# A change to a kernel

A Trainium2 kernel in raw Bass. Each change is traced through the code before it is run; then its result is given, and at the end why.

## The inputs

From the reference program:

~~~python
D_MODEL = 1024
BATCH = 1
SEQ = 512
DEPTH = 2
HEAD_DIM = 64
BLOCK = 128
A_HEADS = 8
A_KV = 2
WINDOW = 128
B_HEADS = 8
B_KV = 2
GRID_W = 64
C_WIDTH = 512
C_GROUPS = 4
C_GROUP_DIM = C_WIDTH // C_GROUPS
CHUNK = 128
N_BRANCH = 3
BRANCH_WIDTH = 512
ROPE_THETA = 10000.0
MEM_LEN = 256
X_HEADS = 4
X_HEAD_DIM = 128
X_WIDTH = X_HEADS * X_HEAD_DIM
D_FF = 2816
CONV_W = 3
ALPHA = (2 * DEPTH) ** 0.25
BETA = (8 * DEPTH) ** -0.25
LN_EPS = 1e-5
RMS_EPS = 1e-6
A_Q_W = A_HEADS * HEAD_DIM
A_KV_W = A_KV * HEAD_DIM
B_Q_W = B_HEADS * HEAD_DIM
B_KV_W = B_KV * HEAD_DIM
IN_SIZES = (A_Q_W, A_KV_W, A_KV_W, B_Q_W, B_KV_W, B_KV_W, 2 * C_WIDTH, N_BRANCH * D_MODEL)
D_IN = sum(IN_SIZES)
EPS = 1e-6
D_FF_2 = 4 * D_MODEL
N_EVEN = (DEPTH + 1) // 2
N_ODD = DEPTH // 2
BLOCK_Q = 128
REL_BUCKETS = 32
REL_MAX_DIST = 128
N_BIAS_HEADS = 8
SSD_D_INNER = D_MODEL
SSD_HEAD_DIM = 64
SSD_HEADS = SSD_D_INNER // SSD_HEAD_DIM
SSD_GROUPS = 4
SSD_STATE = 128
SSD_CONV = 4
RET_HEADS = 4
def setup_inputs(seed=0):
    out = dict(first_inputs(seed))
    for name, value in second_inputs(seed + 1).items():
        if name != "x":
            out[name + "_2"] = value
    return out
def setup_inputs(seed=0):
    import zlib
    import numpy as np
    out = dict(_drawn_inputs(seed))
    spreads = {}
    factors = {'b_gate': 4.392,
     'a_sink': 24.671,
     'b_q_gain': 8.0,
     'b_k_gain': 8.0,
     'c_ln_g': 8.0,
     'c_ln_b': 8.0,
     'c_bs': 8.0,
     'f_conv_b': 4.881,
     'e_conv_b_2': 5.837,
     'e_D_2': 16.477,
     'o_sinks_2': 8.0}
    for name, (base, spread) in spreads.items():
        noise = np.random.default_rng([zlib.crc32(name.encode()), seed]).standard_normal(out[name].shape)
        drawn = base * np.exp(spread * noise) if base else spread * noise
        out[name] = jnp.asarray(drawn.astype(out[name].dtype))
    for name, factor in factors.items():
        out[name] = (out[name] * factor).astype(out[name].dtype)
    return out
~~~

## The kernel

This version passes the check below. Parts that the changes do not touch are left out, as marked.

~~~python
from contextlib import ExitStack
import math
import numpy as np
import concourse.bass as bass
from concourse import mybir
ALU = mybir.AluOpType
ACT = mybir.ActivationFunctionType
AX = mybir.AxisListType.X
F32 = mybir.dt.float32
F32R = mybir.dt.float32r
ds = bass.ds
P = 128
S = 512
D = 1024
KD = D // P
NB = S // P
DEPTH = 2
D_IN = 5632
GATE0 = 2560
D_FF = 2816
MEM = 256
ALPHA = (2 * DEPTH) ** 0.25
# ... lines 23 to 25 left out
WMAX = 8
WRING = 4
HRING = 2
# ... lines 29 to 35 stand in the diff
         "pair": (i[:, None] // 64 == i[None] // 64) / 64.0, "tri": (i[:, None] <= i[None]) * 1.0, "flip": np.eye(P)[::-1]}
    for name, half in (("rotA", 32), ("rotB", 16), ("rotC", 64)):
        m = np.zeros((P, P))
        for o in range(P):
            if o % (2 * half) < half:
                m[o + half, o] = -1.0
            else:
                m[o - half, o] = 1.0
# ... lines 44 to 49 stand in the diff
    def table(d, parts, where):
        half = d // 2
        inv = f(10000.0) ** (-np.arange(half, dtype=np.float32) * f(2.0 / d))
        ang = np.stack([where(p) * inv[p % d % half] for p in range(parts)]).astype(np.float32)
        return np.cos(ang).astype(f), np.sin(ang).astype(f)
    row, col = np.floor(pos / 64).astype(f), (pos % 64).astype(f)
# ... lines 56 to 87 left out
def build(nc, a, out, bias_dram):
    ctx = ExitStack()
    with ctx:
        def sb(name, shape, dt=F32):
            return ctx.enter_context(nc.sbuf_tensor(name, shape, dt))
        W32 = sb("w_raw", [P, WRING, WMAX * P])
        WH = sb("w_high", [P, HRING, WMAX * P], F32R)
        WL = sb("w_low", [P, HRING, WMAX * P], F32R)
        X = sb("x_t", [P, KD, S])
        XH = sb("x_high", [P, KD, S], F32R)
        XL = sb("x_low", [P, KD, S], F32R)
        T = sb("tiles", [P, TT, S])
        R = sb("split_tiles", [P, RT, S], F32R)
        MAT = sb("mats", [P, len(CONSTS), P])
        M = {n: MAT[:, i, :] for i, n in enumerate(CONSTS)}
        mask = sb("mask", [P, 3 * P])
        diag = sb("diag", [P, P])
        zero = sb("zero", [P, 1])
# ... lines 106 to 111 stand in the diff
        Q = ctx.enter_context(nc.psum_tensor("scores", [P, 4, S], F32))
        O = ctx.enter_context(nc.psum_tensor("outs", [P, 2, S], F32))
# ... lines 114 to 116 left out
        sem = {n: ctx.enter_context(nc.semaphore(n)) for n in names}
        w_landed = [ctx.enter_context(nc.semaphore(f"w_landed{i}")) for i in range(WRING)]
        for i, s_ in enumerate(w_landed):
            sem[f"w_landed{i}"] = s_
        class Engine:
            def __init__(self, kind, eng, waits):
                self.kind, self.eng = kind, eng
                self.ticks = {n: 0 for n in names}
                self.landed = [0] * WRING
                self.raw_free = [None] * WRING
# ... lines 127 to 132 stand in the diff
            def tick(self, name, by=1):
                self.ticks[name] += by
                return self.ticks[name]
        def pick(src, idx):
            return src[:, idx:idx + 1, :]
        def fetch(me, w, n, cols):
            s = me.loads % WRING
            me.loads += 1
            me.landed[s] += 16
            if me.sp:
                if me.raw_free[s] is not None:
                    me.sp.wait_ge(sem[me.raw_free[s][0]], me.raw_free[s][1])
                me.sp.dma_start(W32[:, s, 0:n].rearrange("p (k n) -> p k n", n=cols), w).then_inc(w_landed[s], 16)
            return s, me.landed[s]
        def unit(me, w, K, src, bank, cols=P, N=S, ready=None, begin=True, end=True):
# ... lines 148 to 157 left out
                    me.pool.wait_ge(sem["unit_done"], done - HRING)
                me.pool.tensor_copy(WH[:, h, 0:n], W32[:, s, 0:n]).then_inc(sem["pool_done"], 1)
                me.pool.wait_ge(sem["pool_done"], me.seen("pool_done"))
                me.pool.tensor_tensor(WL[:, h, 0:n], W32[:, s, 0:n], WH[:, h, 0:n].bitcast(F32),
                                      ALU.subtract).then_inc(sem["w_split"], 1)
            if me.pe:
                me.pe.wait_ge(sem["w_split"], split)
# ... lines 165 to 167 left out
                for k in range(K):
                    hi, lo = src(k)
                    wh = WH[:, h, k * cols:(k + 1) * cols]
                    wl = WL[:, h, k * cols:(k + 1) * cols]
                    if ready is not None:
                        me.pe.wait_ge(sem["dve_step"], ready[k])
                    me.pe.matmul(o, wh, hi, start=begin and k == 0, stop=False)
                    me.pe.matmul(o, wh, lo, start=False, stop=False)
# ... lines 176 to 181 stand in the diff
            return unit(me, w[:, first:K, :], K - first, lambda k: src(first + k), bank, begin=False)
        def emptied(me, bank):
# ... lines 184 to 186 left out
        def gemm(me, w, K, count, src, evac, N=S):
            for j in range(count):
                done = (unit if K <= KD else long_unit)(me, w(j), K, src, j % 2, **({} if N == S else dict(N=N)))
                if me.dve:
                    me.dve.wait_ge(sem["unit_done"], done)
                    evac(j, G[:, j % 2, 0:N])
                emptied(me, j % 2)
        def wcols(w, lead, k0, K, c0, cols=P):
            v = w if lead is None else w[ds(lead, 1)].rearrange("a r c -> (a r) c") if not isinstance(lead, int) \
                else w[lead]
            v = v[k0:k0 + K * P, c0:c0 + cols] if isinstance(c0, int) else v[k0:k0 + K * P, ds(c0, cols)]
            return v.rearrange("(k p) n -> p k n", p=P)
        def xs(k):
            return XH[:, k, :], XL[:, k, :]
        def split_tiles(me, z, hi, lo):
            if me.kind == "dve":
                me.eng.sem_inc(sem["dve_to_act"], 1)
                me.eng.wait_ge(sem["act_to_dve"], me.seen("act_to_dve"))
                me.eng.tensor_tensor(lo, z, hi.bitcast(F32), ALU.subtract).then_inc(sem["dve_done"], 1)
                me.eng.wait_ge(sem["dve_done"], me.seen("dve_done"))
            if me.kind == "act":
                me.eng.wait_ge(sem["dve_to_act"], me.seen("dve_to_act"))
                me.eng.activation(hi, z, ACT.Copy).then_inc(sem["act_done"], 1)
                me.eng.wait_ge(sem["act_done"], me.seen("act_done"))
                me.eng.sem_inc(sem["act_to_dve"], 1)
        def mm(me, o, l, r, start=True, stop=True):
            return me.eng.matmul(o, l, r, start=start, stop=stop)
        def dve(me, name, *args, **kw):
            if me.kind == "dve":
                fn = {"tt": me.eng.tensor_tensor, "ts": me.eng.tensor_scalar, "stt": me.eng.scalar_tensor_tensor,
                      "cp": me.eng.tensor_copy, "rec": me.eng.reciprocal, "max": me.eng.reduce_max}[name]
                fn(*args, **kw).then_inc(sem["dve_done"], 1)
                me.dve.wait_ge(sem["dve_done"], me.seen("dve_done"))
# ... lines 220 to 227 left out
                me.dve.sem_inc(sem["dve_to_pe"], 1)
                me.dve.wait_ge(sem["pe_to_dve"], me.seen("pe_to_dve"))
            if me.pe:
                me.pe.wait_ge(sem["dve_to_pe"], me.seen("dve_to_pe"))
                calls().then_inc(sem["pe_to_dve"], 1)
# ... lines 233 to 246 left out
        def norm(me, z, dst, g, b=None, sq=None, center=True, eps=1e-5, n=KD, ratio=1.0, parts=None):
# ... lines 248 to 268 left out
                last.then_inc(sem["pe_to_dve"], 1)
            if me.kind == "dve":
                me.eng.wait_ge(sem["pe_to_dve"], me.seen("pe_to_dve"))
# ... lines 272 to 299 left out
                    me.dve.sem_inc(sem["dve_to_pe"], 1)
                    me.dve.wait_ge(sem["pe_to_dve"], me.seen("pe_to_dve"))
                if me.pe:
                    me.pe.wait_ge(sem["dve_to_pe"], me.seen("dve_to_pe"))
                    mm(me, Q[:, 0, :], M[rot], t[:, k, :]).then_inc(sem["pe_to_dve"], 1)
# ... lines 305 to 311 left out
        def to_natural(me, src, dst, nb=NB):
            def calls():
                for c in range(nb):
                    last = me.eng.transpose(Q[:, 0, c * P:(c + 1) * P], src[:, c * P:(c + 1) * P], M["ident"])
                return last
            if me.dve:
                me.dve.sem_inc(sem["dve_to_pe"], 1)
                me.dve.wait_ge(sem["pe_to_dve"], me.seen("pe_to_dve"))
            if me.pe:
                me.pe.wait_ge(sem["dve_to_pe"], me.seen("dve_to_pe"))
                calls().then_inc(sem["pe_to_dve"], 1)
            if me.dve:
                me.dve.tensor_copy(dst,
                                   Q[:, 0, 0:nb * P].rearrange('p (c f) -> p c f', c=nb)).then_inc(sem["dve_done"], 1)
                me.dve.wait_ge(sem["dve_done"], me.seen("dve_done"))
        def softmax(me, maps, nk, scale, bias, pm, sink=None, nmap=4):
# ... lines 328 to 368 left out
        def turn(me, pm, pt, nkb, nmap=4):
# ... lines 370 to 375 left out
                me.dve.sem_inc(sem["dve_to_pe"], 1)
                me.dve.wait_ge(sem["pe_to_dve"], me.seen("pe_to_dve"))
            if me.pe:
                me.pe.wait_ge(sem["dve_to_pe"], me.seen("dve_to_pe"))
                calls().then_inc(sem["pe_to_dve"], 1)
# ... lines 381 to 383 left out
        def gqa(me, qt, kdup, vn, first, nk_of, bias_of, sink, dst_h, dst_l, blk, g, fill=None):
            k0, nk = nk_of
            pm, pt = first
            def scores():
                for m in range(4):
                    b = 64 * (m % 2)
                    last = mm(me, Q[:, m, 0:nk], qt[b:b + 64, 2 * g + m // 2, blk * P:(blk + 1) * P],
                              kdup[b:b + 64, g, k0:k0 + nk])
                return last
            if me.dve:
                me.dve.sem_inc(sem["dve_to_pe"], 1)
                me.dve.wait_ge(sem["pe_to_dve"], me.seen("pe_to_dve"))
            if me.pe:
                me.pe.wait_ge(sem["dve_to_pe"], me.seen("dve_to_pe"))
                scores().then_inc(sem["pe_to_dve"], 1)
# ... lines 399 to 404 left out
            def values():
                for odd in range(2):
                    for b in range(nk // P):
                        rhs = pt[:, b, :].rearrange("p (m q) -> p m q", m=4)[:, odd::2, :]
                        last = mm(me, O[64 * odd:64 * odd + 64, 0, 0:2 * P], vn[:, k0 // P + b, 64 * g:64 * g + 64],
                                  rhs, b == 0, b == nk // P - 1)
                return last
            if me.dve:
                me.dve.sem_inc(sem["dve_to_pe"], 1)
                me.dve.wait_ge(sem["pe_to_dve"], me.seen("pe_to_dve"))
            if me.pe:
                me.pe.wait_ge(sem["dve_to_pe"], me.seen("dve_to_pe"))
                values().then_inc(sem["pe_to_dve"], 1)
# ... lines 418 to 421 left out
        def load(me, *pairs):
            if me.kind == "dve":
                me.eng.sem_inc(sem["dve_to_sp"], 1)
                me.eng.wait_ge(sem["in_landed"], me.seen("in_landed", len(pairs)))
            if me.kind == "sp":
                me.eng.wait_ge(sem["dve_to_sp"], me.seen("dve_to_sp"))
                for dst, src in pairs:
                    with nc.allow_non_contiguous_dma(reason="small parameter columns"):
                        me.eng.dma_start(dst, src).then_inc(sem["in_landed"], 16)
# ... lines 431 to 441 left out
                me.dve.sem_inc(sem["dve_to_pe"], 1)
                me.dve.wait_ge(sem["pe_to_dve"], me.seen("pe_to_dve"))
            if me.pe:
                me.pe.wait_ge(sem["dve_to_pe"], me.seen("dve_to_pe"))
                calls().then_inc(sem["pe_to_dve"], 1)
# ... lines 447 to 449 left out
        PRM = []
# ... lines 451 to 469 left out
                    me.pe.wait_ge(sem["dve_step"], free)
# ... lines 471 to 475 left out
        def mod_out(me, l, i, read):
# ... lines 477 to 480 left out
                me.dve.tensor_copy(T[:, 2, 0:256], O[:, half, 0:256]).then_inc(sem["dve_step"], 1)
            if me.pe:
                me.pe.wait_ge(sem["dve_step"], kept)
                for h in range(2):
                    last = me.pe.transpose(Q[:, 0, h * P:(h + 1) * P], T[:, 2, h * P:(h + 1) * P], M["ident"])
                last.then_inc(sem["pe_step"], 1)
            if me.dve:
                me.dve.wait_ge(sem["pe_step"], turned)
                me.dve.tensor_copy(MD[:, n:n + 8].rearrange("p (j h) -> p h j", h=2),
                                   Q[:, 0, 0:256].rearrange("p (h c) -> p h c", h=2)[:, :, 0:P:32]
                                   ).then_inc(sem["dve_step"], 1)
            return made
        def ring(k):
            return R[:, k % 12, :], R[:, 12 + k % 12, :]
        def conv_ffn(me, l):
            c = PRM[l]
# ... lines 497 to 504 stand in the diff
                layer_params(me, l + 1, start)
            mul = {}
            high, low, gone = {}, {}, {}
# ... lines 508 to 524 left out
                        me.act.wait_ge(sem["dve_step"], mul[q - 2])
                    me.act.wait_ge(sem["unit_done"], done)
                    me.act.activation(acc, o, ACT.Identity, bias=c["f_conv_b"][:, tile:tile + 1],
                                      scale=kc[1]).then_inc(sem["act_step"], 1)
                left, right = me.tick("dve_step"), me.tick("dve_step")
                if me.dve:
                    me.dve.wait_ge(sem["act_step"], first)
                    me.dve.scalar_tensor_tensor(acc[:, 1:S], o[:, 0:S - 1], kc[0], acc[:, 1:S], ALU.mult,
                                                ALU.add).then_inc(sem["dve_step"], 1)
                    me.dve.wait_ge(sem["dve_step"], left)
                    me.dve.scalar_tensor_tensor(acc[:, 0:S - 1], o[:, 1:S], kc[2], acc[:, 0:S - 1], ALU.mult,
                                                ALU.add).then_inc(sem["dve_step"], 1)
                me.bank_freed[b] = ("dve_step", right)
                return right
            def gated(q, ready):
# ... lines 540 to 543 left out
                    me.act.wait_ge(sem["dve_step"], ready[0])
                    me.act.activation(ga, ga, ACT.Gelu).then_inc(sem["act_step"], 1)
                mul[q] = me.tick("dve_step")
                if me.dve:
                    me.dve.wait_ge(sem["act_step"], gelu)
                    me.dve.wait_ge(sem["dve_step"], ready[1])
                    me.dve.tensor_tensor(h, ga, gb, ALU.mult).then_inc(sem["dve_step"], 1)
                high[q] = me.tick("act_step")
                if me.act:
                    if q >= 12:
                        me.act.wait_ge(sem["unit_done"], gone[q - 12])
                    me.act.wait_ge(sem["dve_step"], mul[q])
                    me.act.activation(hi, h, ACT.Copy).then_inc(sem["act_step"], 1)
                low[q] = me.tick("dve_step")
                if me.dve:
                    me.dve.wait_ge(sem["act_step"], high[q])
                    me.dve.tensor_tensor(lo, h, hi.bitcast(F32), ALU.subtract).then_inc(sem["dve_step"], 1)
# ... lines 561 to 568 stand in the diff
            def down(first, last, scale):
                if me.pe:
                    me.pe.wait_ge(sem["dve_step"], low[last - 1])
                for j in range(KD):
                    make = unit if last - first <= KD else long_unit
                    done = make(me, wcols(a["f_w_down"], l, first * P, last - first, j * P), last - first,
                                lambda k: ring(first + k), j % 2)
                    extra()
# ... lines 577 to 596 stand in the diff
            me.params_in[l] = me.tick("params", 16 * (len(cols) + 8))
            me.tables_in[l] = me.tick("tables", 16 * 4)
            if me.sp:
                with nc.allow_non_contiguous_dma(reason="small parameter columns"):
                    if after is not None:
                        me.sp.wait_ge(sem["dve_step"], after)
# ... lines 603 to 605 left out
                                    .broadcast_to([P, S])).then_inc(sem["tables"], 16)
# ... lines 607 to 619 left out
        def mixer(me, l):
# ... lines 621 to 625 left out
            V, U = T[:, 16:20, :], T[:, 9:13, :]
# ... lines 627 to 631 left out
            if me.dve:
                me.dve.wait_ge(sem["params"], me.params_in[l])
                me.dve.wait_ge(sem["tables"], me.tables_in[l])
                me.dve.tensor_scalar(nsink, c["sink"], -1.0, None, ALU.mult).then_inc(sem["dve_step"], 1)
            if me.pe:
# ... lines 637 to 644 stand in the diff
                    me.act.activation(dst, G[:, bank, :], ACT.Gelu).then_inc(sem["act_step"], 1)
                me.bank_freed[bank] = ("act_step", made)
                return made
            def rope_in(bank, done, dst, cos, sin, tmp, gain, after):
                turned, kept = me.tick("dve_step"), me.tick("dve_step")
                if me.dve:
                    me.dve.wait_ge(sem["unit_done"], done)
                    if after is not None:
                        me.dve.wait_ge(sem["pe_step"], after)
                    if gain is None:
                        me.dve.tensor_tensor(tmp, G[:, bank, :], sin, ALU.mult).then_inc(sem["dve_step"], 1)
                        me.dve.tensor_tensor(dst, G[:, bank, :], cos, ALU.mult).then_inc(sem["dve_step"], 1)
                    else:
                        me.dve.scalar_tensor_tensor(tmp, G[:, bank, :], gain, sin, ALU.mult,
                                                    ALU.mult).then_inc(sem["dve_step"], 1)
                        me.dve.scalar_tensor_tensor(dst, G[:, bank, :], gain, cos, ALU.mult,
                                                    ALU.mult).then_inc(sem["dve_step"], 1)
                me.bank_freed[bank] = ("dve_step", kept)
                return turned, kept
            def rope_turn(rot, parts, dst, tmp, free, copied=None):
                turned, kept = parts
                ready = me.tick("pe_step")
                if me.pe:
                    me.pe.wait_ge(sem["dve_step"], max(turned, free))
                    if copied is not None:
                        me.pe.wait_ge(sem["act_step"], copied)
                    mm(me, O[:, 1, :], M[rot], tmp).then_inc(sem["pe_step"], 1)
                made = me.tick("dve_step")
                if me.dve:
                    me.dve.wait_ge(sem["dve_step"], kept)
# ... lines 675 to 681 stand in the diff
                dst = Aq[:, i, :] if i < 4 else T2[:, 2, :]
                parts[i] = rope_in(i % 2, done, dst, cosA, sinA, T2[:, i % 2, :], None, turned_at.get(i - 2))
            def a_turn(i):
                dst = Aq[:, i, :] if i < 4 else T2[:, 2, :]
# ... lines 686 to 689 left out
                me.pe.wait_ge(sem["act_step"], g_v[3])
# ... lines 691 to 1111 left out
            for s in range(34):
# ... lines 1113 to 1123 left out
                    inverse(s)
                if s >= 1:
# ... lines 1126 to 1134 stand in the diff
                done = branch_unit(1, d, d % 2)
                branch_in(1, d, done, d % 2)
                high, low = me.tick("act_step"), me.tick("dve_step")
                if me.act:
                    me.act.wait_ge(sem["unit_done"], pending[37])
                    me.act.wait_ge(sem["dve_step"], merged[d])
                    me.act.activation(XH[:, d, :], mg[:, d, :], ACT.Copy).then_inc(sem["act_step"], 1)
                if me.dve:
                    me.dve.wait_ge(sem["act_step"], high)
                    me.dve.tensor_tensor(XL[:, d, :], mg[:, d, :], XH[:, d, :].bitcast(F32),
                                         ALU.subtract).then_inc(sem["dve_step"], 1)
                made.append(low)
            for j in range(KD):
                done = unit(me, wcols(a["w_mix_out"], l, 0, KD, j * P), KD, xs, j % 2, ready=made if j == 0 else None)
# ... lines 1149 to 1220 stand in the diff
            if me.kind == "pe":
                me.eng.wait_ge(sem["dve_to_pe"], me.seen("dve_to_pe"))
        def handover(me, src):
            sync_pe(me)
            return src
# ... lines 1226 to 1262 left out
        cur = [None]
        def mlp(me, layer):
            w1, w2 = a["mlp_w1_2"][layer], a["mlp_w2_2"][layer]
            start = me.tick("dve_step")
            if me.dve:
                me.dve.sem_inc(sem["dve_step"], 1)
            if me.pe:
                me.pe.wait_ge(sem["dve_step"], start)
            if me.act:
                me.act.wait_ge(sem["dve_step"], start)
            squared, low, gone, added = {}, {}, {}, {}
            def relu2(q, b, done):
                r, h, (hi, lo) = T2[:, q % 4, :], T2[:, 4 + q % 2, :], ring(q)
                relu, high = me.tick("act_step"), me.tick("act_step")
# ... lines 1277 to 1657 left out
                        def scores():
                            for m in range(2):
                                last = mm(me, Q[:, m, 0:nk], q_[64 * m:64 * m + 64, blk * P:(blk + 1) * P],
                                          k_[64 * m:64 * m + 64, 0:nk])
                            return last
# ... lines 1663 to 1678 left out
                        def values():
                            for b in range(blk + 1):
                                last = mm(me, O[:, 0, blk * P:(blk + 1) * P], vn[:, b, :], pt[:, b, 0:P], b == 0,
                                          b == blk)
                            return last
# ... lines 1684 to 1733 left out
                    def scores():
                        for cs in range(NB):
                            last = mm(me, Q[:, cs, cs * P:S], T[:, B + 1, cs * P:(cs + 1) * P], T[:, B, cs * P:S])
                        return last
# ... lines 1738 to 1749 left out
                    def values():
                        for e in range(2):
                            for cs in range(NB):
                                last = mm(me, O[:, e, cs * P:S], vn[:, e, cs, :], E[:, cs, cs * P:S], cs == 0,
                                          cs == NB - 1)
                        return last
# ... lines 1756 to 1796 left out
        def sliding(me):
# ... lines 1798 to 1814 left out
            gemm(me, lambda j: a["o_w_out_2"][0][:, ds(j * P, P)]
                 .rearrange("(k p) n -> p k n", p=P), 12, KD, handover(me, lambda k: (R[:, k, :], R[:, 12 + k, :])),
# ... lines 1817 to 1822 stand in the diff
            diff(me)
            sandwich_out(me)
# ... lines 1825 to 1936 left out
~~~

## The check

Each version is built for the chip and then run in the instruction-level simulator with its race detector on. The run must end, and the outputs must be finite and agree with the reference within bounds. A version can fail by a data race, a semaphore race, a deadlock, NaN or inf, wrong values, a read of memory that it has not written, or a refusal by the build. The simulator fills memory that was never written with NaN and refuses most reads of bytes that still belong to an earlier tile.

## Change 1, to the kernel above

~~~diff
--- before.py
+++ after.py
@@ -29,7 +29,8 @@
 TT = 24
 RT = 24
 LAM_INIT = 0.8 - 0.6 * math.exp(0.0)
-CONSTS = ["ident", "ones", "mean", "pair", "rotA", "rotB", "rotC", "dup0", "dup1", "tri", "flip"]
+CONSTS = ["ident", "ones", "mean", "pair", "rotA", "rotB", "rotC", "dup0", "dup1", "tri", "flip",
+          "row0", "row1", "row2", "row3"]
 def constants():
     i = np.arange(P)
     c = {"ident": np.eye(P), "ones": np.ones((P, P)), "mean": np.full((P, P), 1.0 / D),
@@ -44,6 +45,8 @@
         c[name] = m
     for g in range(2):
         c[f"dup{g}"] = (i[:, None] == 64 * g + i[None] % 64) * 1.0
+    for q in range(4):
+        c[f"row{q}"] = np.repeat((i // 32 == q)[:, None] * 1.0, P, 1)
     mats = np.stack([c[n] for n in CONSTS], 1).astype(np.float32)
     pos = np.arange(S, dtype=np.float32)
     f = np.float32
@@ -106,6 +109,7 @@
         prm = sb("params", [P, 400])
         st = sb("stats", [P, 64])
         T2 = sb("work", [P, 8, S])
+        scale_rows = sb("scales", [P, P])
         MD = sb("modulations", [P, 96])
         c_wide = sb("c_columns", [P, KD, 32])
         G = ctx.enter_context(nc.psum_tensor("gemm", [P, 2, S], F32))
@@ -127,6 +131,7 @@
                 self.loads, self.units = 0, 0
                 self.bank_freed = [None, None]
                 self.params_in, self.tables_in = {}, {}
+                self.x_ready, self.x_done = None, 0
                 self.sp, self.pool, self.act, self.dve, self.pe = (eng if kind == k else None for k in
                                                                    ("sp", "pool", "act", "dve", "pe"))
                 self.seen = Seen([(n, 16 if "landed" in n or n == "out_stored" else 1) for n in waits])
@@ -176,6 +181,42 @@
                     mm = me.pe.matmul(o, wl, hi, start=False, stop=end and k == K - 1)
                 mm.then_inc(sem["unit_done"], 1)
             return done
+        def unit_pair(me, weights, K, src, ready):
+            slots, made = [], []
+            for w in weights:
+                s, landed = fetch(me, w, K * P, P)
+                h = me.units % HRING
+                me.units += 1
+                split = me.tick("w_split")
+                me.raw_free[s] = ("w_split", split)
+                done = me.tick("unit_done")
+                slots.append((h, split))
+                made.append(done)
+                if me.pool:
+                    me.pool.wait_ge(w_landed[s], landed)
+                    if done > HRING:
+                        me.pool.wait_ge(sem["unit_done"], done - HRING)
+                    me.pool.tensor_copy(WH[:, h, 0:K * P], W32[:, s, 0:K * P]).then_inc(sem["pool_done"], 1)
+                    me.pool.wait_ge(sem["pool_done"], me.seen("pool_done"))
+                    me.pool.tensor_tensor(WL[:, h, 0:K * P], W32[:, s, 0:K * P], WH[:, h, 0:K * P].bitcast(F32),
+                                          ALU.subtract).then_inc(sem["w_split"], 1)
+            if me.pe:
+                me.pe.wait_ge(sem["w_split"], slots[1][1])
+                for bank in range(2):
+                    if me.bank_freed[bank] is not None:
+                        me.pe.wait_ge(sem[me.bank_freed[bank][0]], me.bank_freed[bank][1])
+                for k in range(K):
+                    hi, lo = src(k)
+                    me.pe.wait_ge(sem["dve_step"], ready[k])
+                    for bank in range(2):
+                        wh = WH[:, slots[bank][0], k * P:(k + 1) * P]
+                        wl = WL[:, slots[bank][0], k * P:(k + 1) * P]
+                        me.pe.matmul(G[:, bank, :], wh, hi, start=k == 0, stop=False)
+                        me.pe.matmul(G[:, bank, :], wh, lo, start=False, stop=False)
+                        last = me.pe.matmul(G[:, bank, :], wl, hi, start=False, stop=k == K - 1)
+                        if k == K - 1:
+                            last.then_inc(sem["unit_done"], 1)
+            return made
         def long_unit(me, w, K, src, bank):
             first = K - K // 2
             unit(me, w[:, 0:first, :], first, src, bank, end=False)
@@ -497,8 +538,6 @@
             start = me.tick("dve_step")
             if me.dve:
                 me.dve.sem_inc(sem["dve_step"], 1)
-            if me.pe:
-                me.pe.wait_ge(sem["dve_step"], start)
             if me.act:
                 me.act.wait_ge(sem["dve_step"], start)
             if l + 1 < DEPTH:
@@ -561,8 +600,12 @@
             def up(first, last):
                 for q in range(first, last):
                     ready = []
+                    if q == 0:
+                        first_two = unit_pair(me, [wcols(a["f_w_up"], l, 0, KD, half * D_FF) for half in range(2)], KD,
+                                              xs, me.x_ready)
                     for half in range(2):
-                        done = unit(me, wcols(a["f_w_up"], l, 0, KD, q * P + half * D_FF), KD, xs, half)
+                        done = first_two[half] if q == 0 else \
+                            unit(me, wcols(a["f_w_up"], l, 0, KD, q * P + half * D_FF), KD, xs, half)
                         extra()
                         ready.append(convolved(q, half, done))
                     gated(q, ready)
@@ -577,20 +620,264 @@
                     added = me.tick("dve_step")
                     if me.dve:
                         me.dve.wait_ge(sem["unit_done"], done)
+                        me.dve.wait_ge(sem["act_step"], me.x_done)
                         me.dve.scalar_tensor_tensor(X[:, j, :], X[:, j, :], scale, G[:, j % 2, :], ALU.mult,
                                                     ALU.add).then_inc(sem["dve_step"], 1)
                     me.bank_freed[j % 2] = ("dve_step", added)
+                    if last == D_FF // P:
+                        mean_part(me, j, added)
                 for q in range(first, last):
                     gone[q] = done
-                return added
             up(0, 12)
             down(0, 8, ALPHA)
             up(12, 20)
             down(8, 12, 1.0)
             up(20, 22)
-            added = down(12, 22, 1.0)
-            if me.dve:
-                me.dve.wait_ge(sem["dve_step"], added)
+            down(12, 22, 1.0)
+            centred_norm(me, c["ln3_g"], c["ln3_b"], (lambda: None, lambda: None, lambda: None))
+        def mean_part(me, j, added):
+            if me.pe and j >= 1:
+                mm(me, O[:, 0, :], M["mean"], X[:, j - 1, :], j == 1, False)
+            if j == KD - 1:
+                me.mean_made = me.tick("pe_step")
+            if me.pe:
+                me.pe.wait_ge(sem["dve_step"], added)
+                if j == KD - 1:
+                    mm(me, O[:, 0, :], M["mean"], X[:, j, :], False, True).then_inc(sem["pe_step"], 1)
+        def centred_norm(me, g, b, fills):
+            sq, t = [T[:, 16 + j if j < 4 else 5 + j, :] for j in range(KD)], T2
+            moved = []
+            if me.dve:
+                me.dve.wait_ge(sem["pe_step"], me.mean_made)
+            for j in range(KD):
+                moved.append(me.tick("dve_step"))
+                if me.dve:
+                    me.dve.tensor_tensor(X[:, j, :], X[:, j, :], O[:, 0, :], ALU.subtract).then_inc(sem["dve_step"], 1)
+            fills[0]()
+            for j in range(KD):
+                squared = me.tick("act_step")
+                if me.act:
+                    me.act.wait_ge(sem["dve_step"], moved[j])
+                    me.act.activation(sq[j], X[:, j, :], ACT.Square).then_inc(sem["act_step"], 1)
+                if me.pe:
+                    me.pe.wait_ge(sem["act_step"], squared)
+                    for q in range(4):
+                        last = mm(me, O[32 * q:32 * q + 32, 1, 0:P], M["mean"][:, 0:32], sq[j][:, q * P:(q + 1) * P],
+                                  j == 0, j == KD - 1)
+            summed = me.tick("pe_step")
+            if me.pe:
+                last.then_inc(sem["pe_step"], 1)
+            fills[1]()
+            spread = scale_out(me, summed, 1.0, 1e-5)
+            fills[2]()
+            if me.dve:
+                me.dve.wait_ge(sem["pe_step"], spread)
+            me.x_ready = []
+            scaled = {}
+            for j in range(KD + 1):
+                if j < KD:
+                    scaled[j] = me.tick("dve_step")
+                    if me.dve:
+                        me.dve.scalar_tensor_tensor(t[:, j, :], X[:, j, :], g[:, j:j + 1], O[:, 0, :], ALU.mult,
+                                                    ALU.mult).then_inc(sem["dve_step"], 1)
+                    high, me.x_done = me.tick("act_step"), me.tick("act_step")
+                    if me.act:
+                        me.act.wait_ge(sem["dve_step"], scaled[j])
+                        me.act.activation(XH[:, j, :], t[:, j, :], ACT.Identity,
+                                          bias=b[:, j:j + 1]).then_inc(sem["act_step"], 1)
+                        me.act.activation(X[:, j, :], t[:, j, :], ACT.Identity,
+                                          bias=b[:, j:j + 1]).then_inc(sem["act_step"], 1)
+                    scaled["h", j] = high
+                if j > 0:
+                    me.x_ready.append(me.tick("dve_step"))
+                    if me.dve:
+                        me.dve.wait_ge(sem["act_step"], scaled["h", j - 1])
+                        me.dve.scalar_tensor_tensor(XL[:, j - 1, :], t[:, j - 1, :], b[:, j - 1:j],
+                                                    XH[:, j - 1, :].bitcast(F32), ALU.add,
+                                                    ALU.subtract).then_inc(sem["dve_step"], 1)
+        def scale_out(me, summed, ratio, eps):
+            s_ = scale_rows[:]
+            moved, root, rec, spread = me.tick("dve_step"), me.tick("act_step"), me.tick("dve_step"), me.tick("pe_step")
+            if me.dve:
+                me.dve.wait_ge(sem["pe_step"], summed)
+                me.dve.tensor_scalar(s_, O[:, 1, 0:P], 1024.0 * ratio, 1024.0 * eps, ALU.mult,
+                                     ALU.add).then_inc(sem["dve_step"], 1)
+            if me.act:
+                me.act.wait_ge(sem["dve_step"], moved)
+                me.act.activation(s_, s_, ACT.Sqrt).then_inc(sem["act_step"], 1)
+            if me.dve:
+                me.dve.wait_ge(sem["act_step"], root)
+                me.dve.reciprocal(s_, s_).then_inc(sem["dve_step"], 1)
+            if me.pe:
+                me.pe.wait_ge(sem["dve_step"], rec)
+                for q in range(4):
+                    last = mm(me, O[:, 0, q * P:(q + 1) * P], M[f"row{q}"], s_)
+                last.then_inc(sem["pe_step"], 1)
+            return spread
+        def mem_tile(k):
+            t = k if k < 4 else k + 8
+            return R[:, t, 0:MEM], R[:, t, MEM:S]
+        def memory_in(me, turned, merged):
+            me.memory = me.tick("tables", 16)
+            if me.sp:
+                me.sp.wait_ge(sem["pe_step"], turned)
+                me.sp.dma_start(T2[:, 0:4, :].rearrange("p (b k) n -> p b (k n)", b=2),
+                                a["mem"][0].rearrange("(b p) n -> p b n", p=P)).then_inc(sem["tables"], 16)
+            me.memory_low = {}
+        def memory_turn(me, k):
+            hi, lo = mem_tile(k)
+            bank = k % 4
+            flipped, high = me.tick("pe_step"), me.tick("act_step")
+            if me.pe:
+                me.pe.wait_ge(sem["tables"], me.memory)
+                if k >= 4:
+                    me.pe.wait_ge(sem["dve_step"], me.memory_low[k - 4])
+                for b in range(2):
+                    last = me.pe.transpose(Q[:, bank, b * P:(b + 1) * P],
+                                           T2[:, 2 * b + k // 4, (k % 4) * P:(k % 4 + 1) * P], M["ident"])
+                last.then_inc(sem["pe_step"], 1)
+            if me.act:
+                me.act.wait_ge(sem["pe_step"], flipped)
+                me.act.activation(hi, Q[:, bank, 0:MEM], ACT.Copy).then_inc(sem["act_step"], 1)
+            me.memory_low[k] = me.tick("dve_step")
+            if me.dve:
+                me.dve.wait_ge(sem["act_step"], high)
+                me.dve.tensor_tensor(lo, Q[:, bank, 0:MEM], hi.bitcast(F32), ALU.subtract).then_inc(sem["dve_step"], 1)
+        def cross(me, l):
+            c = PRM[l]
+            Kx, Vr = T[:, 0:2, :], T[:, 2:4, :]
+            Vn = T[:, 4:6, :].rearrange("p t (h b f) -> p (t h) b f", h=2, b=2)
+            Qx = T[:, 20:24, :]
+            kept_kv = {}
+            def keys(first, last):
+                for j in range(first, last):
+                    done = unit(me, wcols(a["x_wkv"], l, 0, KD, j * P), KD, mem_tile, j % 2, N=MEM,
+                                ready=[me.memory_low[7]] + [0] * 7 if j == 0 else None)
+                    kept_kv[j] = me.tick("act_step")
+                    if me.act:
+                        me.act.wait_ge(sem["unit_done"], done)
+                        me.act.activation((Kx if j < 4 else Vr)[:, j % 4 // 2, j % 2 * MEM:j % 2 * MEM + MEM],
+                                          G[:, j % 2, 0:MEM], ACT.Copy).then_inc(sem["act_step"], 1)
+                    me.bank_freed[j % 2] = ("act_step", kept_kv[j])
+            centred_norm(me, c["ln1_g"], c["ln1_b"], (lambda: keys(0, 2), lambda: keys(2, 3), lambda: keys(3, 8)))
+            first_two = unit_pair(me, [wcols(a["x_wq"], l, 0, KD, j * P) for j in range(2)], KD, xs, me.x_ready)
+            kept_q, v_made = {}, {}
+            for j in range(4):
+                done = first_two[j] if j < 2 else unit(me, wcols(a["x_wq"], l, 0, KD, j * P), KD, xs, j % 2)
+                kept_q[j] = me.tick("act_step")
+                if me.act:
+                    me.act.wait_ge(sem["unit_done"], done)
+                    me.act.activation(Qx[:, j, :], G[:, j % 2, :], ACT.Copy).then_inc(sem["act_step"], 1)
+                me.bank_freed[j % 2] = ("act_step", kept_q[j])
+                if j == 2:
+                    for h in range(4):
+                        flipped = me.tick("pe_step")
+                        if me.pe:
+                            me.pe.wait_ge(sem["act_step"], kept_kv[4 + h])
+                            for b in range(2):
+                                last = me.pe.transpose(Q[:, h, b * P:(b + 1) * P],
+                                                       Vr[:, h // 2, h % 2 * MEM + b * P:h % 2 * MEM + (b + 1) * P],
+                                                       M["ident"])
+                            last.then_inc(sem["pe_step"], 1)
+                        v_made[h] = me.tick("act_step")
+                        if me.act:
+                            me.act.wait_ge(sem["pe_step"], flipped)
+                            me.act.activation(Vn[:, h, :, :], Q[:, h, 0:MEM].rearrange("p (b f) -> p b f", b=2),
+                                              ACT.Copy).then_inc(sem["act_step"], 1)
+            scored, made_exp, scaled, turned, kept, split = {}, {}, {}, {}, {}, {}
+            def scores(i):
+                pr, blk = i // 4, i % 4
+                scored[i] = me.tick("pe_step")
+                if me.pe:
+                    me.pe.wait_ge(sem["act_step"], max(kept_q[3], v_made[3], kept.get(i - 4, 0)))
+                    for m in range(2):
+                        last = mm(me, Q[:, i % 4, m * MEM:(m + 1) * MEM], Qx[:, 2 * pr + m, blk * P:(blk + 1) * P],
+                                  Kx[:, pr, m * MEM:(m + 1) * MEM])
+                    last.then_inc(sem["pe_step"], 1)
+            def peak(i):
+                nm, sm = st[:, 4 * (i % 4):4 * (i % 4) + 2], st[:, 4 * (i % 4) + 2:4 * (i % 4) + 4]
+                logits = Q[:, i % 4, :].rearrange("p (m k) -> p m k", m=2)
+                probs = T2[:, i % 4, :].rearrange("p (m k) -> p m k", m=2)
+                top, moved = me.tick("dve_step"), me.tick("dve_step")
+                if me.dve:
+                    me.dve.wait_ge(sem["pe_step"], scored[i])
+                    me.dve.tensor_reduce(nm, logits, AX, ALU.max, negate=True).then_inc(sem["dve_step"], 1)
+                    me.dve.wait_ge(sem["dve_step"], top)
+                    me.dve.tensor_scalar(nm, nm, P ** -0.5, None, ALU.mult).then_inc(sem["dve_step"], 1)
+                made_exp[i] = [me.tick("act_step") for _ in range(2)][1]
+                if me.act:
+                    me.act.wait_ge(sem["dve_step"], moved)
+                    for m in range(2):
+                        me.act.activation(probs[:, m, :], logits[:, m, :], ACT.Exp, bias=nm[:, m:m + 1], scale=P ** -0.5,
+                                          accum_out=sm[:, m:m + 1]).then_inc(sem["act_step"], 1)
+            def share(i):
+                sm = st[:, 4 * (i % 4) + 2:4 * (i % 4) + 4]
+                probs = T2[:, i % 4, :].rearrange("p (m k) -> p m k", m=2)
+                rec = me.tick("dve_step")
+                scaled[i] = [me.tick("dve_step") for _ in range(2)][1]
+                if me.dve:
+                    me.dve.wait_ge(sem["act_step"], made_exp[i])
+                    me.dve.reciprocal(sm, sm).then_inc(sem["dve_step"], 1)
+                    me.dve.wait_ge(sem["dve_step"], rec)
+                    for m in range(2):
+                        me.dve.tensor_scalar(probs[:, m, :], probs[:, m, :], sm[:, m:m + 1], None,
+                                             ALU.mult).then_inc(sem["dve_step"], 1)
+            def turn_over(i):
+                turned[i] = me.tick("pe_step")
+                if me.pe:
+                    me.pe.wait_ge(sem["dve_step"], scaled[i])
+                    for b in range(4):
+                        last = me.pe.transpose(Q[:, i % 4, b * P:(b + 1) * P], T2[:, i % 4, b * P:(b + 1) * P],
+                                               M["ident"])
+                    last.then_inc(sem["pe_step"], 1)
+                kept[i] = me.tick("act_step")
+                if me.act:
+                    me.act.wait_ge(sem["pe_step"], turned[i])
+                    me.act.activation(T2[:, 4 + i % 4, :], Q[:, i % 4, :], ACT.Copy).then_inc(sem["act_step"], 1)
+            def values(i):
+                pr, blk = i // 4, i % 4
+                o = O[:, i % 2, 0:2 * P].rearrange("p (m q) -> p m q", m=2)
+                valued, high = me.tick("pe_step"), me.tick("act_step")
+                hi = R[:, 4 + 2 * pr:6 + 2 * pr, blk * P:(blk + 1) * P]
+                lo = R[:, 16 + 2 * pr:18 + 2 * pr, blk * P:(blk + 1) * P]
+                if me.pe:
+                    me.pe.wait_ge(sem["act_step"], kept[i])
+                    if i >= 2:
+                        me.pe.wait_ge(sem["dve_step"], split[i - 2])
+                    for m in range(2):
+                        for b in range(2):
+                            last = mm(me, o[:, m, :], Vn[:, 2 * pr + m, b, :],
+                                      T2[:, 4 + i % 4, (2 * m + b) * P:(2 * m + b + 1) * P], b == 0, b == 1)
+                    last.then_inc(sem["pe_step"], 1)
+                if me.act:
+                    me.act.wait_ge(sem["pe_step"], valued)
+                    me.act.activation(hi, o, ACT.Copy).then_inc(sem["act_step"], 1)
+                split[i] = me.tick("dve_step")
+                if me.dve:
+                    me.dve.wait_ge(sem["act_step"], high)
+                    me.dve.tensor_tensor(lo, o, hi.bitcast(F32), ALU.subtract).then_inc(sem["dve_step"], 1)
+            for i in range(8 + 2):
+                if i < 8:
+                    scores(i)
+                    peak(i)
+                if 1 <= i < 9:
+                    share(i - 1)
+                    turn_over(i - 1)
+                if i >= 2:
+                    values(i - 2)
+            ready = [split[3], split[3], split[7], split[7]]
+            for j in range(KD):
+                done = unit(me, wcols(a["x_wo"], l, 0, 4, j * P), 4, lambda k: (R[:, 4 + k, :], R[:, 16 + k, :]), j % 2,
+                            ready=ready if j == 0 else None)
+                added = me.tick("dve_step")
+                if me.dve:
+                    me.dve.wait_ge(sem["unit_done"], done)
+                    me.dve.wait_ge(sem["act_step"], me.x_done)
+                    me.dve.scalar_tensor_tensor(X[:, j, :], X[:, j, :], ALPHA, G[:, j % 2, :], ALU.mult,
+                                                ALU.add).then_inc(sem["dve_step"], 1)
+                me.bank_freed[j % 2] = ("dve_step", added)
+                mean_part(me, j, added)
+            centred_norm(me, c["ln2_g"], c["ln2_b"], (lambda: None, lambda: None, lambda: None))
         def layer_params(me, l, after):
             c, sp = PRM[l], me.kind == "sp"
             cols = ("b_gate", "c_ln_g", "c_ln_b", "ln1_g", "ln1_b", "ln2_g", "ln2_b", "ln3_g", "ln3_b", "f_conv_b")
@@ -637,8 +924,8 @@
                 me.pe.wait_ge(sem["dve_step"], fresh)
             if me.act:
                 me.act.wait_ge(sem["dve_step"], fresh)
-            def gelu_unit(n, dst, bank):
-                done = unit(me, zi(n), KD, xs, bank)
+            def gelu_unit(n, dst, bank, done=None):
+                done = done or unit(me, zi(n), KD, xs, bank)
                 made = me.tick("act_step")
                 if me.act:
                     me.act.wait_ge(sem["unit_done"], done)
@@ -675,7 +962,9 @@
                     me.dve.wait_ge(sem["pe_step"], ready)
                     me.dve.tensor_tensor(dst, dst, O[:, 1, :], ALU.add).then_inc(sem["dve_step"], 1)
                 return ready, made
-            g_v = [gelu_unit(16 + j, V[:, j, :], j % 2) for j in range(4)]
+            first_two = unit_pair(me, [zi(16), zi(17)], KD, xs, me.x_ready) if me.x_ready else None
+            g_v = [gelu_unit(16 + j, V[:, j, :], j % 2, first_two[j] if first_two and j < 2 else None)
+                   for j in range(4)]
             parts, turned_at, made_q = {}, {}, {}
             def a_unit(i):
                 done = unit(me, zi(i), KD, xs, i % 2)
@@ -1126,9 +1415,12 @@
                     after_unit(s - 1)
                 if 1 <= s < 33:
                     values(s - 1)
+            memory_in(me, valued[31], merged[7])
             for s in range(34, 38):
                 finish(s - 1)
                 issue(s)
+                memory_turn(me, 2 * (s - 34))
+                memory_turn(me, 2 * (s - 34) + 1)
             finish(37)
             made = []
             for d in range(KD):
@@ -1149,72 +1441,15 @@
                 added = me.tick("dve_step")
                 if me.dve:
                     me.dve.wait_ge(sem["unit_done"], done)
+                    me.dve.wait_ge(sem["act_step"], me.x_done)
                     me.dve.scalar_tensor_tensor(X[:, j, :], X[:, j, :], ALPHA, G[:, j % 2, :], ALU.mult,
                                                 ALU.add).then_inc(sem["dve_step"], 1)
                 me.bank_freed[j % 2] = ("dve_step", added)
-            if me.dve:
-                me.dve.wait_ge(sem["dve_step"], added)
+                mean_part(me, j, added)
         def first_layer(me, l):
-            c, sp = PRM[l], me.kind == "sp"
-            pm, pt = T2[:, 0:4, :], T2[:, 4:8, :]
-            residual = lambda j, o: dve(me, "stt", X[:, j, :], X[:, j, :], ALPHA, o, ALU.mult, ALU.add)
             mixer(me, l)
-            norm(me, X[:], X[:], c["ln1_g"], c["ln1_b"], parts=(XH, XL))
-            load(me, (T[:, 0:4, :].rearrange("p (b k) n -> p b (k n)", b=2),
-                      a["mem"][0].rearrange("(b p) n -> p b n", p=P) if sp else None))
-            for k in range(KD):
-                def mt():
-                    for b in range(2):
-                        last = me.eng.transpose(Q[:, 0, b * P:(b + 1) * P],
-                                                T[:, 2 * b + k // 4, (k % 4) * P:(k % 4 + 1) * P], M["ident"])
-                    return last
-                if me.dve:
-                    me.dve.sem_inc(sem["dve_to_pe"], 1)
-                    me.dve.wait_ge(sem["pe_to_dve"], me.seen("pe_to_dve"))
-                if me.pe:
-                    me.pe.wait_ge(sem["dve_to_pe"], me.seen("dve_to_pe"))
-                    mt().then_inc(sem["pe_to_dve"], 1)
-                split_tiles(me, Q[:, 0, 0:MEM], R[:, k, 0:MEM], R[:, k, MEM:S])
-            gemm(me, lambda j: wcols(a["x_wkv"], l, 0, KD, j * P), KD, KD,
-                 handover(me, lambda k: (R[:, k, 0:MEM], R[:, k, MEM:S])),
-                 lambda j, o: dve(me, "cp", T[:, j + 4, 0:MEM], o), N=MEM)
-            gemm(me, lambda j: wcols(a["x_wq"], l, 0, KD, j * P), KD, 4, xs,
-                 lambda j, o: dve(me, "cp", T[:, j, :], o))
-            for h in range(4):
-                to_natural(me, T[:, 8 + h, 0:MEM], T[:, 12 + h, 0:MEM].rearrange("p (c f) -> p c f", c=2), nb=2)
-            for blk in range(NB):
-                def xscore():
-                    for m in range(4):
-                        last = mm(me, Q[:, m, 0:MEM], T[:, m, blk * P:(blk + 1) * P], T[:, 4 + m, 0:MEM])
-                    return last
-                if me.dve:
-                    me.dve.sem_inc(sem["dve_to_pe"], 1)
-                    me.dve.wait_ge(sem["pe_to_dve"], me.seen("pe_to_dve"))
-                if me.pe:
-                    me.pe.wait_ge(sem["dve_to_pe"], me.seen("dve_to_pe"))
-                    xscore().then_inc(sem["pe_to_dve"], 1)
-                softmax(me, 4, MEM, P ** -0.5, None, pm)
-                turn(me, pm, pt, 2)
-                def xval():
-                    for m in range(4):
-                        for b in range(2):
-                            last = mm(me, O[:, 0, m * P:(m + 1) * P], T[:, 12 + m, b * P:(b + 1) * P],
-                                      pt[:, b, m * P:(m + 1) * P], b == 0, b == 1)
-                    return last
-                if me.dve:
-                    me.dve.sem_inc(sem["dve_to_pe"], 1)
-                    me.dve.wait_ge(sem["pe_to_dve"], me.seen("pe_to_dve"))
-                if me.pe:
-                    me.pe.wait_ge(sem["dve_to_pe"], me.seen("dve_to_pe"))
-                    xval().then_inc(sem["pe_to_dve"], 1)
-                split_tiles(me, O[:, 0, :].rearrange("p (m q) -> p m q", m=4), R[:, 0:4, blk * P:(blk + 1) * P],
-                            R[:, 4:8, blk * P:(blk + 1) * P])
-            gemm(me, lambda j: wcols(a["x_wo"], l, 0, 4, j * P), 4, KD,
-                 handover(me, lambda k: (R[:, k, :], R[:, 4 + k, :])), residual)
-            norm(me, X[:], X[:], c["ln2_g"], c["ln2_b"], parts=(XH, XL))
+            cross(me, l)
             conv_ffn(me, l)
-            norm(me, X[:], X[:], c["ln3_g"], c["ln3_b"], sq=T2[:], parts=(XH, XL))
-            sync_pe(me)
         def sync_pe(me):
             if me.kind == "dve":
                 me.eng.sem_inc(sem["dve_to_pe"], 1)
@@ -1817,6 +2052,9 @@
                  set_y)
         def from_second(me):
             cur[0] = me
+            if me.dve:
+                me.dve.wait_ge(sem["dve_step"], me.x_ready[-1])
+                me.dve.wait_ge(sem["act_step"], me.x_done)
             bias_rows(me)
             sandwich_in(me, 0, 0)
             ssd(me)
~~~

### Trace

1. Hunks in order.
- `CONSTS` gains row0..row3; `MAT` grows by 4 x 512 B. `constants()` fills them.
- `scale_rows` is a new [P, P] F32 SBUF tensor. `x_ready` and `x_done` are new state.
- `unit_pair` uses both G banks, both WH/WL slots, `w_split` and `unit_done`.
- `conv_ffn`: PE loses its `start` wait, q == 0 uses the pair, and the last `down` calls `mean_part` on O bank 0.
- New functions: `mean_part`, `centred_norm` (T 9..12 and 16..19, T2, O), `scale_out`, `memory_in`/`memory_turn` (T2 0..3, Q, R 0..3 and 12..15, `tables`), and `cross` (T 0..5 and 20..23, T2, st, R 4..7 and 16..19).
- Mixer: pair for zi(16) and zi(17), memory calls at s = 34..37, and `mean_part`. `first_layer` is reduced. `from_second` gains two waits.

2. Is there space? W32 16384, WH 8192, WL 8192, X/XH/XL 49152, T 49152, R 49152 give 180224. MAT 7680 gives 187904. Mask 1536, diag 512, zero 4, prm 1600 and st 256 give 191812. T2 16384, scales 512, MD 384 and c_wide 1024 give 210116. The usable size by the Trainium skill's SBUF page is about 208 KiB, so about 2,700 B remain on the printed allocations. PSUM stays at G 2 + Q 4 + O 2 = 8 banks.

3. `unit_pair`: can the ring be overwritten? With done = n and n+1, the pool waits for `unit_done` n-2 and n-1, the previous users of the two slots. PE waits for `slots[1][1]`, the later split. At k = 7 the bank 0 matmul increments, then bank 1, matching the tick order. Both `bank_freed` entries are waited on. Nothing the pair needs is issued after the pair, so no cycle forms.

4. `mean_part`: j=0 only waits for added(0). j=1 starts with X[0], already waited for. j=7 adds X[6], waits, then adds X[7] with stop and increments. All eight tiles enter once. In the last `down`, however, `extra()` sits between these accumulations, and `mod_out` reads `O[:, half, 0:256]`. Does `extra()` still hold work then? Its body is left out, so a clobber of O bank 0 cannot be shown or excluded.

5. `centred_norm` arithmetic. The four square matmuls go to O bank 1, quadrants 0, 32, 64 and 96. Start on each clears only its own quadrant, so the interleaved accumulations survive. `s_` = 1024(var+eps), its root is 32·sqrt, its reciprocal is 1/(32·sqrt), and `row{q}` sums 32 equal rows. The result is 1/sqrt(var+eps) for columns qP..qP+P. That closes.

6. Ordering in `centred_norm`. DVE subtracts the mean from X; ACT squares after `moved[j]`. PE overwrites O bank 0 only after `rec`, which follows all subtractions. DVE rereads X after `spread`, which descends from each `moved`, so the same-engine read is covered by semaphores. XL[j-1] waits for `high`, and ACT had waited for `scaled`, so t is landed. Is XL finite and right? (t+b)-XH is the residual of the XH written with the same bias. Yes.

7. X is written by ACT after XH. Every following residual (`down`, wo, mix_out) waits for `act_step` at `x_done`. Layer 0's mixer waits for 0, true at once. `from_second` waits for both. T2 tiles: DVE has waited for `high` of j=7, which is above the X increments of j=0..6, so rope's T2 0..2 writes are ordered after ACT's reads.

8. Removed PE `start` wait. PE now waits for `x_ready[k]`. By k=7 all DVE reads of O bank 0 and all XH/XL writes are past. `start` had only one further DVE increment. The x_ready waits inside `unit_pair` close it.

9. `memory_in`: `tables` goes 64, 80, 144, 160. The mixer's DVE waits for 64 before the work leading to `valued[31]`, and SP waits for that, so 80 has one meaning. The second layer repeats this at 144 and 160. SP blocks only after issuing the fetches that valued[31] needs. The view gives b=2 by 1024, matching mem. The argument `merged` is never waited on. Whether some evacuation still uses T2 0..3 after valued[31] lies in omitted lines.

10. `memory_turn`: banks 0..3, then k=4..7 wait for `memory_low[k-4]`, after both ACT and DVE reads. R 0..3 and 12..15 are overwritten only after `flipped`, so earlier PE reads have finished. Whether branch 1, whose units come later, avoids those tiles is in omitted lines; `cross` writes its own outputs in 4..7 and 16..19, which suggests a branch split of four tiles.

11. Keys: j=0 waits for memory_low[7]; K heads land in T 0..1, V heads in T 2..3. ACT order is keys 0..1, squares, key 2, root, keys 3..7, then XH/X, and the ticks are allocated in that order. V transposes into Q[h] follow `kept_kv[4+h]`. Vn[:, h, b, :] holds keys by features, as the values matmul needs.

12. Attention loop. i=0: score to Q[0], peak, exp to T2[0]; i=1: share(0), turn_over(0) into Q[0] after `scaled[0]`, copy to T2[4]; i=2: values(0) into O[0]. i=4: scores waits for kept[0]; values(0) already ran on PE, so T2[4] may be rewritten by turn_over(4). values(2) waits for split[0]. i=9: values(7). st slot 0 is rewritten at i=4 after share(0). The in-place step on `nm` waits for `top`, and the scaling of `probs` by `sm` waits for `rec`. O's m groups close one after the other.

13. wo: `ready` = [split[3], split[3], split[7], split[7]], and R 4..5 belong to pr=0, R 6..7 to pr=1. That agrees. T 20..23 as Qx is written by ACT; the next tables load waits for `start` after the last scores.

14. Weighing: no printed line produces a failure. The riskiest new access is the memory DMA over T2 0..3, closed as far as printed by `me.sp.wait_ge(sem["pe_step"], turned)`; next is O bank 0 beside `extra()`. A race is the likeliest failure if one exists. The forecast is a pass.

Verdict before the run: it passes the check (chance of passing: 69 in 100).

### Result

The version failed with a semaphore race.

~~~text
SemaphoreRace: DVE (I-10416) increments semaphore 116:dve_step from 1187 to 1188 and is not ordered after PE (I-22980)'s wait for it >= 1186, which can be met by DVE (I-10413) (incremented it to 1186) and also by this update: on hardware the wait may pass after either.
~~~

## Trying a fix

The message says that DVE's increment of `dve_step` from 1187 to 1188 is ordered neither after PE's wait for 1186 nor after the increment to 1186. The numbers fit the tail of `centred_norm` in `cross`, followed by `conv_ffn`: I-10413 writes XL[6] (1186), then come a wait on `act_step` and the write of XL[7] (1187), and I-10416 is `me.dve.sem_inc(sem["dve_step"], 1)` for `start` (1188). PE's wait is likely `ready[6]` in `unit_pair`. The sequencer runs a bare `sem_inc` without waiting for earlier vector writes to complete, so it can stand in for XL[6]'s increment. The change replaced a `norm` by `centred_norm`, which has no final wait, and dropped PE's `start` wait. DVE must wait for `x_ready[-1]` first. The end of `centred_norm` serves all three uses.

~~~diff
--- before.py
+++ after.py
@@ -696,4 +696,6 @@
                                                     XH[:, j - 1, :].bitcast(F32), ALU.add,
                                                     ALU.subtract).then_inc(sem["dve_step"], 1)
+            if me.dve:
+                me.dve.wait_ge(sem["dve_step"], me.x_ready[-1])
         def scale_out(me, summed, ratio, eps):
             s_ = scale_rows[:]
~~~

The new wait makes DVE see 1187 before `start` adds 1188, so that increment follows every one counted by PE's waits for `x_ready`. It depends only on DVE work already issued and on ACT's copies, so it adds no cycle, tick or memory. What remains is what the first fault may have hidden: `extra()` beside the open mean sum in O bank 0, and tile reuse in left-out mixer lines. A pass is somewhat likelier than a second fault. Chance of passing: 70 in 100.

The patched version passed the check.

The pass bears out that the bare `sem_inc` had to follow the `XL` writes; which instruction each id names stays a reading (no chip run). The message says only "is not ordered after PE (I-22980)'s wait"; the missing order after the increment to 1186 is inferred. The patch cures the fault, but also makes DVE wait after ln1 and ln3, where the message names no fault. `mlp` has another bare `sem_inc`; PE and ACT wait there for `start` itself, and what DVE does just before it is in left-out lines.

## Why change 1 failed

The deciding rule is in the Trainium skill's PSUM page: semaphore operations run on the sequencer, which waits only for dispatch of earlier engine work. On a chip PE could multiply an unfinished `XL` tile (not run). Before the change PE waited for `start` itself, a total needing every increment.

The trace in hindsight. Step 8 went wrong. It met the removed `me.pe.wait_ge(sem["dve_step"], start)`, noted "`start` had only one further DVE increment", and closed with "The x_ready waits inside `unit_pair` close it". It assumed that DVE's increments arrive in program order. Waits below `start` are those that this one increment can satisfy early, and only where it is not ordered after the increments that they count; the removed wait for the full total was not.

Asking of each increment at the tail of `centred_norm` and the start of `conv_ffn` whether the engine or the sequencer makes it would have shown this. The `wait_ge` on `act_step` ahead of the `XL[7]` write orders ACT's output, not the DVE write of `XL[6]`. Step 6 checked who writes `XL` but not what else raises the count that publishes it. Step 14's "no printed line produces a failure" falls with step 8: the bare `sem_inc` and the `XL` writes are all printed. The byte sum in step 2 recounts correctly.

To carry over. When a change replaces a wait for a semaphore's full total by waits for earlier counts, check every bare `sem_inc` on that semaphore: unless it is ordered after those waits, or after the increments that they count, it can stand in for an engine write still in flight.
